# A change to a kernel

A Trainium2 kernel in Tile. Each change is traced through the code before it is run; then its result is given, and at the end why.

## The inputs

From the reference program:

~~~python
D_MODEL = 1024
BATCH = 1
SEQ = 256
DEPTH = 2
CTX_LEN = 256
GRID_W = 64
MLA_HEADS = 8
MLA_NOPE = 64
MLA_ROPE = 32
MLA_V = 64
MLA_QK = MLA_NOPE + MLA_ROPE
Q_LORA = 768
KV_LORA = 256
NA_HEADS = 8
NA_DIM = 64
NA_KH = 8
NA_KW = 16
D_FF = 4 * D_MODEL
N_BRANCH = 2
ROPE_BASE = 10000.0
ROPE_PAIRS = MLA_ROPE // 4
EPS = 1e-6
Q_BLOCK = 128
OFF_CQ = N_BRANCH * D_MODEL
OFF_CKV = OFF_CQ + Q_LORA
OFF_KR = OFF_CKV + KV_LORA
OFF_NA = OFF_KR + MLA_ROPE
IN_COLS = OFF_NA + 3 * NA_HEADS * NA_DIM
kernel_name = "hybrid_mla_natten_dit_trunk"
_drawn_inputs = setup_inputs
def setup_inputs(seed: int = 0) -> dict:
    key = jax.random.key(seed)
    ks = jax.random.split(key, 24)
    L = DEPTH
    gain = lambda k, n: 1.0 + _normal(k, (L, n), 0.1)
    return {
        "x": _normal(ks[0], (BATCH, SEQ, D_MODEL), 1.0),
        "c": _normal(ks[1], (BATCH, D_MODEL), 1.0),
        "ctx": _normal(ks[2], (BATCH, CTX_LEN, D_MODEL), 1.0),
        "c_ctx": _normal(ks[3], (D_MODEL,), 1.0),
        "w_ada": _normal(ks[4], (L, D_MODEL, 6 * D_MODEL), D_MODEL ** -0.5),
        "b_ada": _normal(ks[5], (L, 6 * D_MODEL), 0.02),
        "g_attn": gain(ks[6], D_MODEL),
        "w_in": _normal(ks[7], (L, D_MODEL, IN_COLS), D_MODEL ** -0.5),
        "g_qa": gain(ks[8], Q_LORA),
        "w_uq": _normal(ks[9], (L, Q_LORA, MLA_HEADS * MLA_QK), Q_LORA ** -0.5),
        "g_kva": gain(ks[10], KV_LORA),
        "w_ukv": _normal(ks[11], (L, KV_LORA, MLA_HEADS * (MLA_NOPE + MLA_V)), KV_LORA ** -0.5),
        "g_mla_q": gain(ks[12], MLA_QK),
        "g_mla_k": gain(ks[13], MLA_QK),
        "g_na_q": gain(ks[14], NA_DIM),
        "g_na_k": gain(ks[15], NA_DIM),
        "rpb": _normal(ks[16], (L, NA_HEADS, 2 * NA_KH - 1, 2 * NA_KW - 1), 0.1),
        "w_mla_o": _normal(ks[17], (L, MLA_HEADS * MLA_V, D_MODEL), (MLA_HEADS * MLA_V) ** -0.5),
        "w_na_o": _normal(ks[18], (L, NA_HEADS * NA_DIM, D_MODEL), (NA_HEADS * NA_DIM) ** -0.5),
        "w_out": _normal(ks[19], (L, D_MODEL, D_MODEL), D_MODEL ** -0.5),
        "g_mlp": gain(ks[20], D_MODEL),
        "w_ff1": _normal(ks[21], (L, D_MODEL, D_FF), D_MODEL ** -0.5),
        "w_ff2": _normal(ks[22], (L, D_FF, D_MODEL), D_FF ** -0.5),
    }
def setup_inputs(seed=0):
    import zlib
    import numpy as np
    out = dict(_drawn_inputs(seed))
    spreads = {}
    factors = {'g_attn': 3.37,
     'g_qa': 8.0,
     'g_kva': 3.461,
     'g_mla_q': 8.0,
     'g_mla_k': 8.0,
     'g_na_q': 8.0,
     'g_na_k': 8.0,
     'rpb': 8.0}
    for name, (base, spread) in spreads.items():
        noise = np.random.default_rng([zlib.crc32(name.encode()), seed]).standard_normal(out[name].shape)
        drawn = base * np.exp(spread * noise) if base else spread * noise
        out[name] = __import__('jax').numpy.asarray(drawn.astype(out[name].dtype))
    for name, factor in factors.items():
        out[name] = (out[name] * factor).astype(out[name].dtype)
    return out
~~~

## The kernel

This version passes the check below. Parts that the changes do not touch are left out, as marked.

~~~python
from contextlib import ExitStack, nullcontext
import concourse.bass as bass
import concourse.tile as tile
from concourse import mybir
from concourse._compat import with_exitstack
F32 = mybir.dt.float32
F32R = mybir.dt.float32r
AF = mybir.ActivationFunctionType
ALU = mybir.AluOpType
AX = mybir.AxisListType.X
D = 1024
KD = 8
DEPTH = 2
LC = 256
LX = 256
TT = LC + LX
GW = 64
ROWS = LX // GW
NH = 8
NOPE = 64
RD = 32
HD = 64
QK = NOPE + RD
QL = 768
KVL = 256
DFF = 4096
OFF_CQ = 2 * D
OFF_CKV = OFF_CQ + QL
OFF_KR = OFF_CKV + KVL
OFF_NA = OFF_KR + RD
RW = 31
RPB = 15 * RW
EPS = 1e-6
NRAW, NHL, NTMP = 5, 3, 5
NG0 = (6, 8)
CQ = ((0,1,2),(3,4,5),())
NSP = (4, 4, 4)
QSC = float(QK) ** -0.5
NSC = float(HD) ** -0.5
@with_exitstack
def trunk(ctx: ExitStack, tc, t):
    nc = tc.nc
    PSUM = bass.MemoryType.PSUM
    const = ctx.enter_context(tc.tile_pool(name="const", bufs=1))
    wp = ctx.enter_context(tc.tile_pool(name="w", bufs=1))
    act = ctx.enter_context(tc.tile_pool(name="act", bufs=1))
    sp = ctx.enter_context(tc.tile_pool(name="sp", bufs=1))
    pp = ctx.enter_context(tc.tile_pool(name="pp", bufs=1, space=PSUM))
    BANKS = {"A": 2, "B": 3, "C": 2, "D": 1}
    def ps(tag):
        return pp.tile([128, 512], F32, tag="ps" + tag, name="ps" + tag, bufs=BANKS[tag])
    cyc = [0]
    def psx():
        cyc[0] += 1
        return ps("ABCBABC"[cyc[0] % 7])
    ident = const.tile([128, 128], F32, name="ident")
    nc.sync.dma_start(out=ident, in_=t["ident"])
    rev = const.tile([128, 128], F32, name="rev")
    wmask = const.tile([128, GW], F32, name="wmask")
    ropec = const.tile([128, 2, 2, RD], F32, name="ropec")
    ropeq = const.tile([128, DEPTH, 2, 2, RD], F32, name="ropeq")
    gqr = const.tile([128, DEPTH, RD], F32, name="gqr")
    gkr = const.tile([128, DEPTH, RD], F32, name="gkr")
    gcm = const.tile([QK, DEPTH], F32, name="gcm")
    gcn = const.tile([128, DEPTH], F32, name="gcn")
    def bc(ap2d):
        return bass.AP(tensor=ap2d.tensor, offset=ap2d.offset, ap=[[0, 128]] + list(ap2d.ap))
    ones = const.tile([128, 4], F32, name="ones")
# ... lines 69 to 72 left out
    m32 = const.tile([128, 128], F32, name="m32")
    mhalf = const.tile([128, 1], F32, name="mhalf")
    nc.vector.memset(mhalf, -0.5)
    NPR = 48 + 8 + 8 + 6 + 2
    prow = [const.tile([NPR, 128], F32, name=f"prow{l}") for l in range(DEPTH)]
    crow = const.tile([16, 128], F32, name="crow")
    pT = const.tile([128, DEPTH, NPR], F32, name="pT")
    cT = const.tile([128, 16], F32, name="cT")
    xT_d = tc.dram_tile([128, KD, TT], F32, name="xT_d")
    g_d = tc.dram_tile([128, 16, TT], F32, name="g_d")
    def mm3(out, sh, sl, mh, ml, first, last):
        nc.tensor.matmul(out, sh, mh, start=first, stop=False)
        nc.tensor.matmul(out, sh, ml, start=False, stop=False)
        nc.tensor.matmul(out, sl, mh, start=False, stop=last)
    def raw_tile():
        return wp.tile([128, 1024], F32, tag="raw", name="raw", bufs=NRAW)
    def hl_tile():
        hi = wp.tile([128, 1024], F32R, tag="whi", name="whi", bufs=NHL)
        lo = wp.tile([128, 1024], F32R, tag="wlo", name="wlo", bufs=NHL)
        return hi, lo
    def v3(tl, k, n):
        return tl[:, : k * n].rearrange("p (k n) -> p k n", k=k)
    def wraw(w, k0, kc, c0, cols, alt=None):
        raw = v3(alt() if alt else raw_tile(), kc, cols)
        nc.sync.dma_start(
            out=raw,
            in_=w[k0 * 128:(k0 + kc) * 128, c0:c0 + cols].rearrange("(k p) f -> p k f", p=128),
        )
        return raw
    def wsplit(src, k, n):
        hi, lo = hl_tile()
        hi, lo = v3(hi, k, n), v3(lo, k, n)
        nc.scalar.activation(out=hi, in_=src, func=AF.Copy)
        nc.vector.tensor_tensor(out=lo, in0=src, in1=hi.bitcast(F32), op=ALU.subtract)
        return hi, lo
    def proj_a(w, k0, kc, f0, nf, moves, cols, evac, bank=None):
        mh, ml = moves
        N = cols.stop - cols.start
        per = 8 // kc
        for f in range(0, nf, per):
            raw = wraw(w, k0, kc, (f0 + f) * 128, per * 128)
            h, lo = wsplit(raw, kc, per * 128)
            for j in range(per):
                fs = slice(j * 128, (j + 1) * 128)
                o = (ps(bank[(f + j) % len(bank)]) if bank else psx())[:, :N]
                for k in range(kc):
                    mm3(o, h[:, k, fs], lo[:, k, fs], mh(k)[:, cols], ml(k)[:, cols], k == 0, k == kc - 1)
                evac(f + j, o)
                flush()
                step()
    def proj_tail(w, k0, fs, moves, halves, evac, hook):
        mh, ml = moves
        hl = [wsplit(wraw(w, k0, 8, f * 128, 128), 8, 128) for f in fs]
        for s_, c in halves:
            for i, (f, (h, lo)) in enumerate(zip(fs, hl)):
                o = psx()[:, :c.stop - c.start]
                for k in range(8):
                    hook(s_, i, k)
                    mm3(o, h[:, k], lo[:, k], mh(k)[:, c], ml(k)[:, c], k == 0, k == 7)
                evac(f, s_, c, o)
    side = []
    def step(n=1):
        while n and side:
            if next(side[0], side) is side:
                side.pop(0)
            else:
                n -= 1
    def rsqrt(dst, src):
        n = 1
        for d in src.shape[1:]:
            n *= d
        e = mhalf[:, 0:1].to_broadcast([128, n])
        return nc.gpsimd.tensor_tensor(out=dst, in0=src, in1=e, op=ALU.pow)
    silu = const.tile([128, KD, 32], F32, name="silu")
    modT = [const.tile([128, 48, 2], F32, name=f"modT{l}") for l in range(DEPTH)]
    A1 = [const.tile([128, KD, 2], F32, name=f"A1_{l}") for l in range(DEPTH)]
    A2 = [const.tile([128, KD, 2], F32, name=f"A2_{l}") for l in range(DEPTH)]
    G1 = [const.tile([128, KD, 2], F32, name=f"G1_{l}") for l in range(DEPTH)]
    def mod_use(l, j, f, n, m, zs=(0, 1)):
        if j in (1, 4):
            go = 48 if j == 1 else 56
            A = (A1 if j == 1 else A2)[l]
            nc.vector.scalar_tensor_tensor(
                out=A[:, f:f + n, zs[0]:zs[-1] + 1], in0=m, scalar=1.0,
                in1=pT[:, l, go + f:go + f + n].unsqueeze(2).to_broadcast([128, n, len(zs)]),
                op0=ALU.add, op1=ALU.mult)
        if j == 2:
            nc.vector.tensor_scalar(out=G1[l][:, f:f + n, zs[0]:zs[-1] + 1], in0=m, scalar1=0.5, scalar2=None, op0=ALU.mult)
    def ada_unit(l, j, f, bank="C", alt=None, defer=False, n=2):
        c0 = j * 8 + f
        o = ps(bank)
        for r in range(2):
            raw = wraw(t["w_ada"][l], r * 4, 4, c0 * 128, n * 128, alt)
# ... lines 166 to 172 left out
        s = sp.tile([128, 256], F32, tag="ada", name="ada", bufs=2)
        nc.scalar.activation(out=s[:, :n * 128], in_=o[:, :n * 128], func=AF.Copy)
        def second():
            o2 = ps(bank)
            for b in range(n):
                nc.tensor.transpose(o2[:, b * 128:(b + 1) * 128], s[:, b * 128:(b + 1) * 128], ident)
            m = modT[l][:, c0:c0 + n, :]
            nc.vector.tensor_reduce(
                out=m, in_=o2[:, :n * 128].rearrange("p (b g z) -> p b z g", b=n, g=4)[:, :, 0:2, :],
                op=ALU.add, axis=AX,
            )
            nc.vector.tensor_tensor(
                out=m, in0=m, in1=pT[:, l, c0:c0 + n].unsqueeze(2).to_broadcast([128, n, 2]), op=ALU.add)
            mod_use(l, j, f, n, m)
        if not defer:
            return second()
        ada_late.append(second)
    ada_late = []
    def ada_side(parts, acc):
        for l, j, zs in parts:
            accs = [acc(z) for z in zs]
            for k in range(KD):
                raw = wraw(t["w_ada"][l], k, 1, j * D, D)[:, 0]
                for z, tiles in zip(zs, accs):
                    sc = silu[:, k, z:z + 1]
                    c = 0
                    for a in tiles:
                        w = a.shape[-1]
                        if k == 0:
                            nc.vector.tensor_scalar(out=a, in0=raw[:, c:c + w], scalar1=sc, scalar2=None, op0=ALU.mult)
                        else:
                            nc.vector.scalar_tensor_tensor(out=a, in0=raw[:, c:c + w], scalar=sc, in1=a,
# ... lines 205 to 207 left out
            red = sp.tile([128, 64], F32, tag="red", name="red", bufs=2)
            for i, (z, tiles) in enumerate(zip(zs, accs)):
                c = 0
                for a in tiles:
                    for h in range(0, a.shape[-1], 512):
                        b = sp.tile([128, TT], F32, tag="tmp", name="ada", bufs=NTMP)
# ... lines 214 to 219 left out
            o = ps("C")
            nc.tensor.matmul(o[:, :32 * n], m32, red[:, :32 * n], start=True, stop=True)
            m = modT[l][:, j * 8:j * 8 + 8, zs[0]:zs[-1] + 1]
            for q in range(4):
                qs = slice(32 * q, 32 * q + 32)
                nc.vector.tensor_tensor(
                    out=m[qs], in0=o[qs, :32 * n].rearrange("p (z c q) -> p q c z", z=n, q=4)[:, q],
                    in1=pT[qs, l, j * 8:j * 8 + 8].unsqueeze(2).to_broadcast([32, 8, n]), op=ALU.add)
            mod_use(l, j, 0, 8, m, zs)
            yield
    def r_tok(acc, T, col):
        nt = T // 128
        o = ps("D")
        for i in range(nt):
            nc.tensor.matmul(o[:, i:i + 1], acc[:, i * 128:(i + 1) * 128], ones[:, col:col + 1],
                             start=True, stop=True)
        ms = sp.tile([128, 4], F32, tag="ms", name="ms", bufs=2)
        nc.vector.tensor_scalar(out=ms[:, :nt], in0=o[:, :nt], scalar1=EPS, scalar2=None, op0=ALU.add)
        r = sp.tile([128, 4], F32, tag="rt", name="rt", bufs=4)
        rsqrt(r[:, :nt], ms[:, :nt])
        return r
    def r_bcast(r, T, bank="D"):
        o = ps(bank)
        for i in range(T // 128):
            nc.tensor.matmul(o[:, i * 128:(i + 1) * 128], r[:, i:i + 1].to_broadcast([128, 128]), ident,
                             start=True, stop=True)
        return o
    def sumsq_k(acc, k, xT, cols):
        if k == 0:
            nc.scalar.activation(out=acc[:, cols], in_=xT[:, k, cols], func=AF.Square)
            return
        sq = sp.tile([128, TT], F32, tag="tmp", name="sq", bufs=NTMP)
        nc.scalar.activation(out=sq[:, cols], in_=xT[:, k, cols], func=AF.Square)
        nc.vector.tensor_tensor(out=acc[:, cols], in0=acc[:, cols], in1=sq[:, cols], op=ALU.add)
    def rms_a(acc, cols, bank, pin=False):
        n = (cols.stop - cols.start) // 128
        o = ps(bank)
        for i in range(n):
            mm = nc.tensor.matmul(o[:, 256 + i:257 + i], acc[:, cols.start + i * 128:cols.start + (i + 1) * 128],
                                  ones[:, 0:1], start=True, stop=True)
            if pin:
                tc.keep_in_program_order(mm)
        ms = sp.tile([128, 4], F32, tag="ms", name="ms", bufs=2)
        nc.vector.tensor_scalar(out=ms[:, :n], in0=o[:, 256:256 + n], scalar1=EPS, scalar2=None, op0=ALU.add)
        r = sp.tile([128, 4], F32, tag="rt", name="rt", bufs=4)
        rsqrt(r[:, :n], ms[:, :n])
        return o, r, n
    def rms_b(o, r, n, pin=False):
        for i in range(n):
            mm = nc.tensor.matmul(o[:, i * 128:(i + 1) * 128], r[:, i:i + 1].to_broadcast([128, 128]), ident,
                                  start=True, stop=True)
            if pin:
                tc.keep_in_program_order(mm)
        return o
    def norm_apply(k, xT, R, A, SH, hh, hl, streams, half=False):
        u = sp.tile([128, TT], F32, tag="tmp", name="u", bufs=NTMP)
        for s, c in streams:
            nc.vector.scalar_tensor_tensor(out=u[:, c], in0=xT[:, k, c], scalar=A[:, k, s:s + 1],
                                           in1=R[:, :c.stop - c.start] if half else R[:, c],
                                           op0=ALU.mult, op1=ALU.mult)
        for s, c in streams:
            nc.scalar.activation(out=hh[:, k, c], in_=u[:, c], func=AF.Identity, bias=SH[:, k, s:s + 1])
        for s, c in streams:
            nc.vector.scalar_tensor_tensor(out=hl[:, k, c], in0=u[:, c], scalar=SH[:, k, s:s + 1],
                                           in1=hh[:, k, c].bitcast(F32), op0=ALU.add, op1=ALU.subtract)
    def atile(tag, T=TT, dt=F32R, n=8):
        a = act.tile([128, 4096], dt, tag=tag, name=tag, bufs=2 if tag in "hG" else 1)
        return a[:, :n * T].rearrange("p (k n) -> p k n", k=n)
    def load_rows(l, eng):
        o = 0
        for src, n in ((t["b_ada"][l], 48), (t["g_attn"][l], 8), (t["g_mlp"][l], 8), (t["g_qa"][l], 6),
                       (t["g_kva"][l], 2)):
            eng.dma_start(out=prow[l][o:o + n, :], in_=src.rearrange("(r q) -> r q", q=128))
            o += n
    def rows_t(l):
        o = ps("D")
        nc.tensor.transpose(o[:, :NPR], prow[l], ident[:NPR, :NPR])
        nc.vector.tensor_copy(pT[:, l, :], o[:, :NPR])
    warm = const.tile([128, 1], F32, name="warm")
# ... lines 299 to 302 left out
    xpool = pre_ctx.enter_context(tc.tile_pool(name="pre", bufs=1))
    xT = xpool.tile([128, KD, TT], F32, name="xT")
    gcm2 = const.tile([NOPE, DEPTH], F32, name="gcm2")
    gcn2 = const.tile([128, DEPTH], F32, name="gcn2")
    xrow = act.tile([128, 4096], F32, tag="G", name="xrow", bufs=2).rearrange("p (i d) -> p i d", i=4)
# ... lines 308 to 311 left out
    o = ps("D")
# ... lines 313 to 315 left out
    e = const.tile([128, 16], F32, name="e")
    nc.scalar.activation(out=e, in_=cT, func=AF.Exp, scale=-1.0)
    nc.vector.tensor_scalar(out=e, in0=e, scalar1=1.0, scalar2=None, op0=ALU.add)
    nc.vector.reciprocal(out=e, in_=e)
# ... lines 320 to 323 left out
    def block_sum():
        id4 = ident.rearrange("p (q i) -> p i q", q=4)
        nc.vector.tensor_reduce(out=m32[:, 0:32], in_=id4, op=ALU.add, axis=AX)
        nc.vector.tensor_copy(m32[:, 32:128].rearrange("p (q i) -> p q i", q=3),
                              m32[:, 0:32].unsqueeze(1).to_broadcast([128, 3, 32]))
# ... lines 329 to 341 left out
    def late_gains():
        keep, v = tc.keep_in_program_order, nc.vector
        keep(v.memset(gcm[NOPE:QK, :], 1.0))
        keep(v.tensor_scalar(out=gqr, in0=gqr, scalar1=QSC, scalar2=None, op0=ALU.mult))
        keep(v.scalar_tensor_tensor(out=gcm[0:NOPE], in0=gcm[0:NOPE], scalar=QSC, in1=gcm2, op0=ALU.mult, op1=ALU.mult))
        keep(v.scalar_tensor_tensor(out=gcn, in0=gcn, scalar=NSC, in1=gcn2, op0=ALU.mult, op1=ALU.mult))
        for l in range(DEPTH):
            keep(v.tensor_tensor(out=ropeq[:, l].rearrange("p a b d -> p (a b) d"),
                                 in0=ropec.rearrange("p a b d -> p (a b) d"),
                                 in1=gqr[:, l, :].unsqueeze(1).to_broadcast([128, 4, RD]), op=ALU.mult))
    def load_xT(k):
        o = ps("AABBBABB"[k])
        for i in range(4):
            nc.tensor.transpose(o[:, i * 128:(i + 1) * 128], xrow[:, i, k * 128:(k + 1) * 128], ident)
        if k % 2:
            nc.vector.tensor_copy(xT[:, k, :], o)
        else:
            nc.scalar.activation(out=xT[:, k, :], in_=o, func=AF.Copy)
    for k in range(KD):
        load_xT(k)
    ss0 = const.tile([128, 4], F32, name="ss0")
    for i in range(4):
        junk = xpool.tile([128, D], F32, tag="junk", name="junk", bufs=1)
        nc.scalar.activation(out=junk, in_=xrow[:, i], func=AF.Square, accum_out=ss0[:, i:i + 1])
    nc.vector.tensor_scalar(out=ss0, in0=ss0, scalar1=1.0 / D, scalar2=EPS, op0=ALU.mult, op1=ALU.add)
    r0 = sp.tile([128, 4], F32, tag="rt", name="rt", bufs=4)
    rsqrt(r0, ss0)
    R0p = r_bcast(r0, TT, "A")
    R0 = sp.tile([128, TT], F32, tag="acc", name="R0", bufs=2)
    nc.vector.tensor_copy(R0, R0p)
    spare = act.tile([128, 6144], F32, tag="M", name="spare", bufs=1).rearrange("p (i n) -> p i n", i=6)
    nalt = [0]
    def alt():
        nalt[0] += 1
        return spare[:, nalt[0] % 6]
    both = [(0, slice(0, LC)), (1, slice(LC, TT))]
    nxt = []
    def flush():
        while ada_late:
            ada_late.pop(0)()
    for l in range(DEPTH):
        last = l == DEPTH - 1
# ... lines 384 to 386 left out
        TQ = c_q.stop - c_q.start
# ... lines 388 to 390 left out
        SH1, SH2, GT2 = modT[l][:, 0:8, :], modT[l][:, 24:32, :], modT[l][:, 40:48, :]
        hh, hl = nxt[:2] if l else (atile("h"), atile("h"))
        groups = ((0, 1), (1, 1), (2, 2), (4, 2), (6, 2))
        def ada2(gi):
            if gi < len(groups):
                k, n = groups[gi]
                ada_unit(0, 1, k, "C", alt, True, n)
                ada_unit(0, 0, k, "D", alt, True, n)
                flush()
# ... lines 400 to 418 left out
        nc.sync.dma_start(out=xT_d, in_=xT)
        def ckv_pair(pair, outs, hook=None):
            n = 0
            for wh, wl, ks in ckv_w:
                for j, k in enumerate(ks):
                    if hook:
                        hook(k)
                    for o, tk in zip(outs, pair):
                        cs = slice(tk * 128, (tk + 1) * 128)
                        mm3(o[:, :KVL + RD], hh[:, k, cs], hl[:, k, cs], wh[:, j], wl[:, j], k == 0, k == KD - 1)
        def ckv_load(i):
            kc = (3, 3, 2)[i]
            h, lo = wsplit(wraw(w_in, 3 * i, kc, OFF_CKV, KVL + RD), kc, KVL + RD)
            return h, lo, list(range(3 * i, 3 * i + kc))
        def ckv_hook(k):
            if k == 4:
                nxt.append(rms_a(nxt[2], both[1][1], "C", True))
            if k == 7:
                nxt[3](1, rms_b(*nxt[4], True))
# ... lines 438 to 443 left out
        ap = ap_ctx.enter_context(tc.tile_pool(name=f"attn{l}", bufs=1))
        ch, cl = atile("G"), atile("G")
        def lat_evac(f, g, src, cols, acc, first):
            n = cols.stop - cols.start
            sq = acc if first else sp.tile([128, TT], F32, tag="tmp", name="sq", bufs=NTMP)
            nc.scalar.activation(out=sq[:, :n], in_=src, func=AF.Square)
            if not first:
                nc.vector.tensor_tensor(out=acc[:, :n], in0=acc[:, :n], in1=sq[:, :n], op=ALU.add)
            nc.scalar.activation(out=ch[:, f, cols], in_=src, func=AF.Copy, scale=g)
            nc.vector.scalar_tensor_tensor(out=cl[:, f, cols], in0=src, scalar=g,
                                           in1=ch[:, f, cols].bitcast(F32), op0=ALU.mult, op1=ALU.subtract)
        mqk = act.tile([128, 6144], F32, tag="M", name="mqk", bufs=1)
        mqk = mqk.rearrange("p (t h d) -> p t h d", t=8, h=NH)
        mq, mk = mqk[:, 0:4], mqk[:, 4:8]
        mv = ap.tile([128, 4, NH, HD], F32, tag="v", name="mv", bufs=1)
        kr = ap.tile([128, 4, RD], F32, tag="kr", name="kr", bufs=1)
        krs = ap.tile([128, 4], F32, tag="krs", name="krs", bufs=1)
        turn = [0]
        def proj_b(load, nk, act_h, act_l, toks, N, evac, banks=None):
            tiles = [load(i) for i in range(nk)]
            total = sum(len(x[2]) for x in tiles)
# ... lines 465 to 483 left out
        H = lambda k: hh[:, k]
        Lo = lambda k: hl[:, k]
        def loader(w, k0, c0, W, kper, kc):
            def f(i):
                raw = wraw(w, k0 + i * kper, kper, c0, W)
                h, lo = wsplit(raw, kper, W)
                return h, lo, list(range(i * kper, (i + 1) * kper))
            return f
        def small(tag, n=8, bufs=4):
            return sp.tile([128, n], F32, tag=tag, name=tag, bufs=bufs)
        def sqt():
            return sp.tile([128, TT], F32, tag="tmp", name="sq", bufs=NTMP)
        def head_ss(dst, src, n, dim, scale=1.0):
            sq = sqt()[:, :n * dim].rearrange("p (h d) -> p h d", h=n)
            nc.scalar.activation(out=sq, in_=src, func=AF.Square, scale=scale)
            nc.vector.tensor_reduce(out=dst, in_=sq, op=ALU.add, axis=AX)
        def fin_r(dst, ss, dim):
            nc.gpsimd.tensor_scalar(out=ss, in0=ss, scalar1=1.0 / dim, scalar2=EPS, op0=ALU.mult, op1=ALU.add)
            rsqrt(dst, ss)
        def hstat(name):
            return ap.tile([128, 4, NH], F32, name=name)
        def rope(z, tab, lt, n):
            a = sp.tile([128, 256], F32, tag="ro", name="ro", bufs=2)[:, :n * RD].rearrange("p (h d) -> p h d", h=n)
            b = sp.tile([128, 256], F32, tag="ro", name="ro", bufs=2)[:, :n * RD].rearrange("p (h d) -> p h d", h=n)
            cs = tab[:, lt, 0, :].unsqueeze(1).to_broadcast([128, n, RD])
            sn = tab[:, lt, 1, :].unsqueeze(1).to_broadcast([128, n, RD])
            nc.gpsimd.tensor_tensor(out=a, in0=z, in1=cs, op=ALU.mult)
            nc.gpsimd.tensor_tensor(out=b, in0=z, in1=sn, op=ALU.mult)
            zz, aa, bb = (x.rearrange("p h (a b d) -> p h a b d", a=2, b=2) for x in (z, a, b))
            for i in range(2):
                nc.gpsimd.tensor_tensor(out=zz[:, :, :, i], in0=aa[:, :, :, i], in1=bb[:, :, :, 1 - i], op=ALU.add)
        kvss = ap.tile([128, 4], F32, name="kvss")
        ckt = {}
        def ckv_evac(tk, o):
            z = sp.tile([128, TT], F32, tag="tmp", name="ckt", bufs=NTMP)
# ... lines 519 to 538 left out
        accq = sp.tile([128, TT], F32, tag="acc", name="accq", bufs=2)
# ... lines 540 to 556 left out
        rk = ap.tile([128, 4], F32, name="rk")
        fin_r(rk, kvss, KVL)
        def gate_evac(f, o):
            g = sp.tile([128, TT], F32, tag="tmp", name="g", bufs=NTMP)
            nc.scalar.activation(out=g[:, :TQ], in_=o, func=AF.Tanh, scale=0.5)
            nc.scalar.dma_start(out=g_d[:, f, :TQ], in_=g[:, :TQ])
        ngate = [0]
        def gates(n, bank="A"):
            for _ in range(n):
                f = ngate[0]
                proj_a(w_in, 0, KD, f, 1, (H, Lo), c_q, lambda _, o: gate_evac(f, o), bank)
                ngate[0] += 1
        if l == 0:
            block_sum()
            side.append(ada_side(((0, 2, (0, 1)),), lambda z: [ap.tile([128, TT], F32, tag="P", name="ada", bufs=4)
# ... lines 572 to 576 left out
        def q_stat(tk):
            fin_r(qrs[:, tk, :], qrs[:, tk, :], QK)
            nc.gpsimd.tensor_scalar(out=qrs[:, tk, :], in0=qrs[:, tk, :], scalar1=rq[:, tk - q0:tk - q0 + 1],
                                    scalar2=0.0, op0=ALU.mult, op1=ALU.add)
        def q_fin(tk):
            z = mq[:, tk, :, NOPE:QK]
            if tk >= 2:
                rope(z, ropeq[:, l], tk - 2, NH)
            else:
                nc.gpsimd.tensor_tensor(out=z, in0=z, in1=gqr[:, l, :].unsqueeze(1).to_broadcast([128, NH, RD]),
                                        op=ALU.mult)
        def k_stat(tk):
            ss = krr[:, tk, :]
            nc.gpsimd.tensor_scalar(out=ss, in0=ss, scalar1=krs[:, tk:tk + 1], scalar2=0.0, op0=ALU.add, op1=ALU.add)
            fin_r(krr[:, tk, :], ss, QK)
            nc.gpsimd.tensor_scalar(out=krz[:, tk, :], in0=krr[:, tk, :], scalar1=rk[:, tk:tk + 1], scalar2=0.0,
                                    op0=ALU.mult, op1=ALU.add)
        for h0, n in ((0, 3), (3, 3), (6, 2)):
            def evac(tk, o):
                dst = mq[:, tk, h0:h0 + n, :]
                nc.scalar.activation(out=dst, in_=o.rearrange("p (h d) -> p h d", h=n), func=AF.Copy)
                head_ss(qrs[:, tk, h0:h0 + n], dst, n, QK, rq[:, tk - q0:tk - q0 + 1])
                if h0 == 6:
                    q_stat(tk)
                if tk % 2:
                    step()
            proj_b(loader(t["w_uq"][l], 0, h0 * QK, n * QK, 3, 2), 2, lambda k: ch[:, k], lambda k: cl[:, k],
                   list(range(q0, 4)), n * QK, evac)
        for hf in range(2):
            def evac(tk, o):
                hs = slice(hf * 4, (hf + 1) * 4)
                src = o.rearrange("p (h d) -> p h d", h=4)
                rs = rk[:, tk:tk + 1]
                dst = mk[:, tk, hs, 0:NOPE]
                nc.vector.tensor_copy(dst, src[:, :, 0:NOPE])
                nc.scalar.activation(out=mv[:, tk, hs, :], in_=src[:, :, NOPE:128], func=AF.Copy, scale=rs)
                head_ss(krr[:, tk, hs], dst, 4, NOPE, rs)
                if hf == 1:
                    k_stat(tk)
                if tk % 2:
                    step()
            proj_b(loader(t["w_ukv"][l], 0, hf * 512, 512, 2, 1), 1, lambda k: ch[:, 6 + k], lambda k: cl[:, 6 + k],
                   [0, 1, 2, 3], 512, evac)
        def k_fin(tk):
            z = mk[:, tk, :, 0:NOPE]
            nc.gpsimd.tensor_tensor(out=z, in0=z, in1=krz[:, tk, :].unsqueeze(2).to_broadcast([128, NH, NOPE]),
                                    op=ALU.mult)
            nc.gpsimd.tensor_tensor(out=mk[:, tk, :, NOPE:QK], in0=kr[:, tk, :].unsqueeze(1).to_broadcast([128, NH, RD]),
                                    in1=krr[:, tk, :].unsqueeze(2).to_broadcast([128, NH, RD]), op=ALU.mult)
# ... lines 626 to 631 left out
        def qk_tile(n=TT):
            tag = "qk" if n == TT else "qq"
            return ap.tile([128, n], F32R, tag=tag, name="qk", bufs=8 if not last else 4)
        def split_ps(hi, lo, src, g=None):
            if g is None:
                nc.scalar.activation(out=hi, in_=src, func=AF.Copy)
                nc.vector.tensor_tensor(out=lo, in0=src, in1=hi.bitcast(F32), op=ALU.subtract)
            else:
                nc.scalar.activation(out=hi, in_=src, func=AF.Copy, scale=g)
                nc.vector.scalar_tensor_tensor(out=lo, in0=src, scalar=g, in1=hi.bitcast(F32),
                                               op0=ALU.mult, op1=ALU.subtract)
        def prep_mla(h):
            o = ps("C")
            for tk in range(q0, 4):
                nc.tensor.transpose(o[:QK, tk * 128:(tk + 1) * 128], mq[:, tk, h, :], ident)
            qh, ql = qk_tile(TQ), qk_tile(TQ)
            split_ps(qh[:QK], ql[:QK], o[:QK, c_q], gcm[:, l:l + 1])
            o = ps("C")
            for tk in range(4):
                nc.tensor.transpose(o[:QK, tk * 128:(tk + 1) * 128], mk[:, tk, h, :], ident)
            kh, kl = qk_tile(), qk_tile()
            split_ps(kh[:QK, :], kl[:QK, :], o[:QK, :])
            return qh, ql, kh, kl, h
        def score_mla(o, p, tk, K):
            qh, ql, kh, kl, _ = p
            cs = slice((tk - q0) * 128, (tk - q0 + 1) * 128)
            mm3(o, qh[:QK, cs], ql[:QK, cs], kh[:QK, :K], kl[:QK, :K], True, True)
        def prep_na(hp):
# ... lines 660 to 671 left out
            for h in (2 * hp, 2 * hp + 1):
                bias = ap.tile([128, 2, ROWS, GW], F32, tag="bias", name="bias", bufs=3 + l)
# ... lines 674 to 683 left out
        def softmax(tiles, K):
# ... lines 685 to 692 left out
            for (o, b), nm in zip(tiles, nms):
                pt = ap.tile([128, TT], F32, tag="P", name="P", bufs=4)
# ... lines 695 to 703 left out
        def soft(p, toks, K):
            P = []
            for tk in toks:
                o = ps("B")[:, :K]
                score_mla(o, p, tk, K)
                nm = small("nm", 1)
                nc.vector.tensor_reduce(out=nm, in_=o, op=ALU.max, axis=AX, negate=True)
                pt = ap.tile([128, TT], F32, tag="P", name="P", bufs=4)
                s = small("sm", 1)
# ... lines 713 to 715 left out
                nm = nm2
                nc.scalar.activation(out=pt[:, :K], in_=o, func=AF.Exp, bias=nm, scale=sc, accum_out=s)
                ri = small("ri", 1)
                nc.vector.reciprocal(out=ri, in_=s)
                nc.vector.tensor_scalar(out=pt[:, :K], in0=pt[:, :K], scalar1=ri, scalar2=None, op0=ALU.mult)
                P.append(pt)
            return flip(P, K, ident)
        def flip(P, K, perm):
            out = []
            for kp in range(K // 256):
# ... lines 726 to 730 left out
                pT_ = ap.tile([128, 2, 256], F32, tag="PT", name="PT", bufs=4)
                if kp == 0:
                    nc.scalar.activation(out=pT_, in_=o.rearrange("p (a n) -> p a n", a=2), func=AF.Copy)
                else:
                    nc.vector.tensor_copy(pT_, o.rearrange("p (a n) -> p a n", a=2))
                out.append(pT_)
            return out
        groups = ([] if last else [([0, 1], LC, 0)]) + [([2, 3], TT, 1)]
        def mix(yo, st, K, vsel, hp, ta, tb):
            oc = slice(st * 256, (st + 1) * 256)
            nkt = K // 128
            for kt in reversed(range(nkt)):
                for z, tr in ((1, tb), (0, ta)):
                    lead = z == 1 and kt == nkt - 1
                    with nullcontext() if lead else tc.high_priority(2000):
                        mm = nc.tensor.matmul(
                            yo[z * 64:(z + 1) * 64, oc], vsel(kt, 2 * hp + z), tr[kt // 2][:, kt % 2, :],
                            start=kt == nkt - 1, stop=kt == 0, tile_position=(0, z * 64))
                    if not lead:
                        tc.keep_in_program_order(mm)
        def attend_mla(vsel, ev):
            nxt = prep_mla(0)
            for hp in range(NH // 2):
                pa = nxt
                pb = prep_mla(2 * hp + 1)
                yo = ps("D")
                for gi, (toks, K, st) in enumerate(groups):
                    ta = soft(pa, toks, K)
                    if gi == len(groups) - 1 and hp < NH // 2 - 1:
                        nxt = prep_mla(2 * hp + 2)
                    tb = soft(pb, toks, K)
                    mix(yo, st, K, vsel, hp, ta, tb)
                ev(hp, yo[:, c_q])
        def attend_na(vsel, ev):
            nxt = prep_na(0)
            for hp in range(NH // 2):
                qh, ql, kh, kl, biases = nxt
                yo = ps("D")
                def scores(os, tk, K, head):
                    cs = slice((tk - q0) * 128, (tk - q0 + 1) * 128)
                    for n, (q_, k_) in enumerate(((qh, kl), (ql, kh), (qh, kh))):
                        for z in (1, 0):
                            zs = slice(z * HD, (z + 1) * HD)
                            lead = head and n == 0 and z
                            with nullcontext() if lead else tc.high_priority(2000):
                                mm = nc.tensor.matmul(os[z], q_[zs, cs], k_[zs, :K], start=n == 0, stop=n == 2)
                            if not lead:
                                tc.keep_in_program_order(mm)
                for gi, (toks, K, st) in enumerate(groups):
                    P = [[], []]
                    if K == LC:
# ... lines 782 to 784 left out
                        for i, tk in enumerate(toks):
                            for z, pt in enumerate(softmax([(b[:, i * LC:(i + 1) * LC], None) for b in banks], K)):
                                P[z].append(pt)
                    else:
                        for tk in toks:
                            banks = [ps("B"), ps("B")]
                            scores(banks, tk, K, True)
                            bs = [b[:, tk - 2].rearrange("p i j -> p (i j)") for b in biases]
                            for z, pt in enumerate(softmax(list(zip(banks, bs)), K)):
                                P[z].append(pt)
                    if gi == len(groups) - 1 and hp < NH // 2 - 1:
                        nxt = prep_na(hp + 1)
                    ta, tb = (flip(p, K, rev) for p in P)
                    mix(yo, st, K, vsel, hp, ta, tb)
                ev(hp, yo[:, c_q])
        yv = act.tile([128, 4096], F32, tag="G", name="yv", bufs=2)
        y1 = yv[:, :2048].rearrange("p (k n) -> p k n", k=4)
        nv = yv[:, 2048:].rearrange("p (t n) -> p t n", t=4)
        def ev_y1(hp, o):
            nc.scalar.activation(out=y1[:, hp, c_q], in_=o, func=AF.Copy)
        attend_mla(lambda kt, h: mv[:, kt, h, :], ev_y1)
        nqk = act.tile([128, 4096], F32, tag="G", name="nqk", bufs=2).rearrange("p (t n) -> p t n", t=8)
        nrs = ap.tile([128, 8, NH], F32, name="nrs")
        def chunk_na(part, half, toks):
            def evac(tk, o):
                cs = slice(half * 256, (half + 1) * 256)
                if part == 2:
                    nc.scalar.activation(out=nv[:, tk, cs], in_=o, func=AF.Copy)
                    return
                i = 4 * part + tk
                nc.scalar.activation(out=nqk[:, i, cs], in_=o, func=AF.Copy)
                head_ss(nrs[:, i, half * 4:half * 4 + 4], nqk[:, i, cs].rearrange("p (h d) -> p h d", h=4), 4, HD)
                if half == 1:
                    fin_r(nrs[:, i, :], nrs[:, i, :], HD)
                    z = nqk[:, i, :].rearrange("p (h d) -> p h d", h=NH)
                    nc.gpsimd.tensor_tensor(out=z, in0=z, in1=nrs[:, i, :].unsqueeze(2).to_broadcast([128, NH, HD]),
                                            op=ALU.mult)
            proj_b(loader(w_in, 0, OFF_NA + part * 512 + half * 256, 256, 4, 8), 2, H, Lo, toks, 256, evac, "one")
            if (part, half) in ((0, 1), (2, 0), (2, 1)):
                step(2)
        if l == 0:
            av = []
            def acc_v(z):
                if z == 0:
                    av[:] = [ap.tile([128, 2, D], F32, tag="v", name="ada", bufs=1)]
                return [av[0][:, z]]
            side.append(ada_side(((0, 4, (0, 1)), (0, 3, (0, 1))), acc_v))
        for part in (1, 0, 2):
            for half in range(2):
                chunk_na(part, half, list(range(q0, 4)) if part == 0 else [0, 1, 2, 3])
        ym = act.tile([128, 6144], F32R, tag="M", name="ym", bufs=1).rearrange("p (z k n) -> p z k n", z=3, k=4)
        nc.scalar.activation(out=ym[:, 2, :, c_q], in_=y1[:, :, c_q], func=AF.Copy)
        def ev_y2(hp, o):
            nc.scalar.activation(out=ym[:, 0, hp, c_q], in_=o, func=AF.Copy)
            nc.vector.tensor_tensor(out=ym[:, 1, hp, c_q], in0=o, in1=ym[:, 0, hp, c_q].bitcast(F32), op=ALU.subtract)
        attend_na(lambda kt, h: nv[:, kt, h * HD:(h + 1) * HD], ev_y2)
        gates(16 - ngate[0])
        step(99)
        ap_ctx.close()
        po_ctx = ExitStack()
        po = po_ctx.enter_context(tc.tile_pool(name=f"post{l}", bufs=1))
        xT = po.tile([128, KD, TQ], F32, name="xT")
        gh, gl = atile("h", TQ), atile("h", TQ)
        y1l = po.tile([128, 8 * TQ], F32R, tag="fl", name="y1l", bufs=1)[:, :2048].rearrange("p (k n) -> p k n", k=4)
        for k in range(4):
            nc.vector.tensor_tensor(out=y1l[:, k, c_q], in0=y1[:, k, c_q], in1=ym[:, 2, k, c_q].bitcast(F32),
                                    op=ALU.subtract)
        wa, wb = t["w_mla_o"][l], t["w_na_o"][l]
        ys = ((lambda k: ym[:, 2, k, c_q], lambda k: y1l[:, k, c_q]), (lambda k: ym[:, 0, k, c_q], lambda k: ym[:, 1, k, c_q]))
        def acc_g(z):
            return [po.tile([128, 2, D], F32, tag="gx", name="ada", bufs=2)[:, 0]]
        def gate_load(f):
            g = po.tile([128, 2, 2, TQ], F32, tag="gx", name="g2", bufs=2 if l == 0 else 3)
            for b in range(2):
                nc.scalar.dma_start(out=g[:, b], in_=g_d[:, 8 * b + f:8 * b + f + 2, :TQ])
            return g
        g2s = [gate_load(0), gate_load(2)]
        for f in range(0, 8, 2):
            if f == 4:
                nc.scalar.dma_start(out=xT, in_=xT_d[:, :, c_q])
            g2f = g2s[f // 2]
            wab = [wsplit(wraw(w_, 0, 4, f * 128, 256), 4, 256) for w_ in (wa, wb)]
            for j in range(2):
                zs = [None, None]
                fs = slice(j * 128, (j + 1) * 128)
                g2 = g2f[:, :, j]
                for b in (0, 1):
                    (h, lo), (yh, yl) = wab[b], ys[b]
                    o = psx()[:, :TQ]
                    for k in range(4):
                        mm3(o, h[:, k, fs], lo[:, k, fs], yh(k), yl(k), k == 0, k == 3)
# ... lines 876 to 879 left out
                eng = nc.vector if f + j >= 6 else nc.gpsimd
                m = sp.tile([128, TT], F32, tag="tmp", name="m", bufs=NTMP)
                eng.tensor_tensor(out=m[:, :TQ], in0=g2[:, 0], in1=g2[:, 1], op=ALU.add)
                nc.scalar.activation(out=gh[:, f + j, :], in_=m[:, :TQ], func=AF.Copy)
                eng.tensor_tensor(out=gl[:, f + j, :], in0=m[:, :TQ], in1=gh[:, f + j, :].bitcast(F32),
                                  op=ALU.subtract)
                step()
            if f < 4:
                g2s.append(gate_load(f + 4))
        streams = [(1, slice(0, LX))] if last else both
        loc = slice(0, TQ)
        def res_one(gate, f, s_, c, o):
            nc.vector.scalar_tensor_tensor(out=xT[:, f, c], in0=o, scalar=gate[:, f, s_:s_ + 1],
                                           in1=xT[:, f, c], op0=ALU.mult, op1=ALU.add)
        def res_add(gate, then=None):
            def f_(f, o):
                for s_, c in streams:
                    res_one(gate, f, s_, c, o[:, c])
                if then:
                    then(f, loc)
            return f_
        def last_product(w, k0, moves, gate, acc, then):
            sq = lambda f, c: sumsq_k(acc, f, xT, c)
            def ev(f, s_, c, o):
                res_one(gate, f, s_, c, o)
                sq(f, c)
            if last:
                proj_a(w, k0, KD, 0, 8, moves, loc, res_add(gate, sq))
                return [rms_b(*rms_a(acc, loc, "D"))]
            Rs = []
            def hook(s_, i, k):
                if (s_, i, k) == (1, 1, 0):
                    Rs.append(rms_a(acc, both[0][1], "D", True))
                if (s_, i, k) == (1, 1, 5):
                    then(rms_b(*Rs[0], True))
            proj_a(w, k0, KD, 0, 6, moves, loc, res_add(gate, sq))
            proj_tail(w, k0, (6, 7), moves, both, ev, hook)
            return acc
        if l == 0:
            rows_t(1)
        mh, ml = atile("G", TQ), atile("G", TQ)
        def norm_2(i, R):
            for k in range(KD):
                norm_apply(k, xT, R, A2[l], SH2, mh, ml, [streams[i]], True)
        acc2 = sp.tile([128, TT], F32, tag="acc", name="acc", bufs=2)
        Rs = last_product(t["w_out"][l], 0, (lambda k: gh[:, k], lambda k: gl[:, k]), G1[l], acc2,
                          lambda R: norm_2(0, R))
        if last:
            norm_2(0, Rs[0])
        R2 = []
        def ff1_hook(f):
            if f == 1:
                R2.append(rms_a(Rs, both[1][1], "C", True))
            if f == 2:
                norm_2(1, rms_b(*R2[0], True))
        def ff1(g):
            if g % 2 == 0:
                ah, al = atile("h", TQ), atile("h", TQ)
            else:
                ah = act.tile([128, 4096], F32R, tag="M", name="fa", bufs=1)[:, :8 * TQ].rearrange("p (k n) -> p k n", k=8)
                al = po.tile([128, 8 * TQ], F32R, tag="fl", name="fl", bufs=1).rearrange("p (k n) -> p k n", k=8)
            def ev(f, o):
                r = sp.tile([128, TT], F32, tag="tmp", name="r", bufs=NTMP)
                nc.scalar.activation(out=r[:, :TQ], in_=o, func=AF.Relu)
                s = sp.tile([128, TT], F32, tag="tmp", name="s", bufs=NTMP)
                nc.vector.tensor_tensor(out=s[:, :TQ], in0=r[:, :TQ], in1=r[:, :TQ], op=ALU.mult)
                nc.scalar.activation(out=ah[:, f, :], in_=s[:, :TQ], func=AF.Copy)
                nc.gpsimd.tensor_tensor(out=al[:, f, :], in0=s[:, :TQ], in1=ah[:, f, :].bitcast(F32), op=ALU.subtract)
            n0 = 0
            if g == 0 and not last:
                n0 = 3
                hls = [wsplit(wraw(t["w_ff1"][l], 0, KD, f * 128, 128), KD, 128) for f in range(n0)]
                os = [psx() for _ in range(n0)]
                for s_, c in both:
                    for f, (o, (h, lo)) in enumerate(zip(os, hls)):
                        if s_ == 0:
                            ff1_hook(f)
                        for k in range(KD):
                            mm3(o[:, c], h[:, k], lo[:, k], mh[:, k, c], ml[:, k, c], k == 0, k == KD - 1)
                for f, o in enumerate(os):
                    ev(f, o)
                    step()
            proj_a(t["w_ff1"][l], 0, KD, g * 8 + n0, 8 - n0, (lambda k: mh[:, k], lambda k: ml[:, k]), loc,
                   lambda f, o: ev(f + n0, o),
                   "BCCD" if last else None)
            return ah, al
        def ff2(g, a):
            if g == 3:
                acc = sp.tile([128, TT], F32, tag="acc", name="acc", bufs=2)
                nh = [atile("h"), atile("h")]
                def norm_1(i, R):
                    for k in range(KD):
                        norm_apply(k, xT, R, A1[1], modT[1][:, 0:8], *nh, [both[i]], True)
                acc = last_product(t["w_ff2"][l], g * 8, (lambda k: a[0][:, k], lambda k: a[1][:, k]), GT2, acc,
                                   lambda R: norm_1(0, R))
                nxt.extend((*nh, acc, norm_1))
                return
            proj_a(t["w_ff2"][l], g * 8, 8, 0, 8, (lambda k: a[0][:, k], lambda k: a[1][:, k]), loc, res_add(GT2))
            step(4)
        if last:
            yo = [[ps(b) for b in "AB"] for _ in range(2)]
            xtok = po.tile([128, 2, D], F32, name="xtok")
            g2row = po.tile([128, D], F32, name="g2row")
        def to_tokens():
            for f in range(0, KD, 2):
                o = ps("C")
                for j in range(2):
                    for i in range(2):
                        nc.tensor.transpose(o[:, i * 256 + j * 128:i * 256 + (j + 1) * 128],
                                            xT[:, f + j, i * 128:(i + 1) * 128], ident)
                nc.scalar.activation(out=xtok[:, :, f * 128:(f + 2) * 128],
                                     in_=o.rearrange("p (i n) -> p i n", i=2), func=AF.Copy)
            for h in range(2):
                o = ps("C")
                for f in range(4):
                    nc.tensor.matmul(o[:, f * 128:(f + 1) * 128], GT2[:, h * 4 + f, 1:2].to_broadcast([128, 128]), ident,
                                     start=True, stop=True)
                nc.vector.tensor_copy(g2row[:, h * 512:(h + 1) * 512], o)
        def ff2_tok(g, a):
            for k in range(8):
                raw = wraw(t["w_ff2"][l], g * 8 + k, 1, 0, D)
                wh, wl = wsplit(raw, 1, D)
                first, end = g == 0 and k == 0, g == 3 and k == 7
                for i in range(2):
                    ts = slice(i * 128, (i + 1) * 128)
                    for j in range(2):
                        js = slice(j * 512, (j + 1) * 512)
                        mm3(yo[i][j], a[0][:, k, ts], a[1][:, k, ts], wh[:, 0, js], wl[:, 0, js], first, end)
                        if end:
                            xo = po.tile([128, 512], F32, tag="xo", name="xo", bufs=4)
# ... lines 1010 to 1012 left out
        if l == 0:
            side.append(ada_side(((0, 5, (0, 1)), (1, 1, (0, 1)), (1, 0, (0, 1)), (1, 2, (1,)), (1, 4, (1,)),
                                  (1, 3, (1,)), (1, 5, (1,))), acc_g))
        second = ff2_tok if last else ff2
        prev = ff1(0)
        if last:
            to_tokens()
        for g in range(1, 4):
# ... lines 1021 to 1028 left out
_INS = ["x", "c", "ctx", "c_ctx", "w_ada", "b_ada", "g_attn", "w_in", "g_qa", "w_uq", "g_kva", "w_ukv",
        "g_mla_q", "g_mla_k", "g_na_q", "g_na_k", "rpb", "w_mla_o", "w_na_o", "w_out", "g_mlp", "w_ff1", "w_ff2"]
def _consts():
    import numpy as np
    pairs = RD // 4
    inv = (np.float32(10000.0) ** (-np.arange(pairs, dtype=np.float32) / np.float32(pairs))).astype(np.float32)
    tok = np.arange(LX)
    ar = (tok // GW).astype(np.float32)[:, None] * inv
    ac = (tok % GW).astype(np.float32)[:, None] * inv
    cr, sr, cc, sc = (f(a).astype(np.float32) for a in (ar, ac) for f in (np.cos, np.sin))
    C = np.concatenate([cr, cr, cc, cc], 1)
    S = np.concatenate([sr, -sr, sc, -sc], 1)
    rope = np.stack([C, S], 1).reshape(2, 128, 2, RD).transpose(1, 0, 2, 3)
    col = np.arange(GW)
    st = np.clip(col - 8, 0, GW - 16)
    ok = (col[None, :] >= st[:, None]) & (col[None, :] < st[:, None] + 16)
    m = np.where(ok, np.float32(0), np.float32(-1e30)).astype(np.float32)[::-1]
    z = np.zeros((GW, GW), np.float32)
# ... lines 1047 to 1053 left out
def kernel(**inputs):
# ... lines 1055 to 1063 left out
    for name, a in src.items():
        arrays[f"in_{name}_dram"] = a
        t[name] = nc.dram_tensor(f"in_{name}_dram", a.shape, _mybir.dt.from_np(a.dtype), kind="ExternalInput").ap()
    t["out"] = nc.dram_tensor("out_0_dram", (1, LX, D), F32, kind="ExternalOutput").ap()
# ... lines 1068 to 1072 left out
~~~

## The check

Each version is built for the chip and then run in the instruction-level simulator with its race detector on. The run must end, and the outputs must be finite and agree with the reference within bounds. A version can fail by a data race, a semaphore race, a deadlock, NaN or inf, wrong values, a read of memory that it has not written, or a refusal by the build. The simulator fills memory that was never written with NaN and refuses most reads of bytes that still belong to an earlier tile. Tile gives a tile its slot at its first write; tiles of one tag take their slots in the order in which the code first writes them, while other ready work may be reordered; a deadlock over slots is found when the kernel is built. The race detector takes semaphore waits and drains, with what follows from them, as order. Queue order serves between TensorE's matmuls and transposes, except in the row-tile case below; on another engine it does not order a compute instruction's write after an earlier compute instruction's read, whatever the distance. It also counts as data races, when nothing orders them, two engines on one PSUM bank and 32-partition quadrant, reads included; two matmuls from different row tiles of one tiling mode into one bank and quadrant; and two Pool instructions in which different Q7 cores both read or both write the same 16 partitions, the cores being counted from each operand's start partition. A wait on an engine's compute instruction covers its earlier compute instructions. Most reads of SBUF or PSUM bytes last written under another tensor's name are refused, padding included.

## Change 1, to the kernel above

~~~diff
--- before.py
+++ after.py
@@ -105,7 +105,7 @@
         nc.scalar.activation(out=hi, in_=src, func=AF.Copy)
         nc.vector.tensor_tensor(out=lo, in0=src, in1=hi.bitcast(F32), op=ALU.subtract)
         return hi, lo
-    def proj_a(w, k0, kc, f0, nf, moves, cols, evac, bank=None):
+    def proj_a(w, k0, kc, f0, nf, moves, cols, evac, bank=None, hook=None):
         mh, ml = moves
         N = cols.stop - cols.start
         per = 8 // kc
@@ -116,6 +116,8 @@
                 fs = slice(j * 128, (j + 1) * 128)
                 o = (ps(bank[(f + j) % len(bank)]) if bank else psx())[:, :N]
                 for k in range(kc):
+                    if hook:
+                        hook(f + j, k)
                     mm3(o, h[:, k, fs], lo[:, k, fs], mh(k)[:, cols], ml(k)[:, cols], k == 0, k == kc - 1)
                 evac(f + j, o)
                 flush()
@@ -904,8 +906,8 @@
                 res_one(gate, f, s_, c, o)
                 sq(f, c)
             if last:
-                proj_a(w, k0, KD, 0, 8, moves, loc, res_add(gate, sq))
-                return [rms_b(*rms_a(acc, loc, "D"))]
+                proj_a(w, k0, KD, 0, 8, moves, loc, res_add(gate, lambda f, c: (then(f), sq(f, c))))
+                return acc
             Rs = []
             def hook(s_, i, k):
                 if (s_, i, k) == (1, 1, 0):
@@ -917,21 +919,35 @@
             return acc
         if l == 0:
             rows_t(1)
-        mh, ml = atile("G", TQ), atile("G", TQ)
+        NM = TQ + 2 * l
+        mh, ml = atile("G", NM), atile("G", NM)
+        R2s = sp.tile([128, TQ], F32, tag="acc", name="R2s", bufs=2) if last else None
+        if last:
+            shift = SH2[:, :, 1:2].to_broadcast([128, KD, 2])
+            nc.scalar.activation(out=mh[:, :, TQ:NM], in_=shift, func=AF.Copy)
+            nc.vector.tensor_tensor(out=ml[:, :, TQ:NM], in0=shift, in1=mh[:, :, TQ:NM].bitcast(F32), op=ALU.subtract)
+        def gained(k):
+            g = A2[l][:, k, 1:2]
+            nc.scalar.activation(out=mh[:, k, loc], in_=xT[:, k], func=AF.Copy, scale=g)
+            nc.vector.scalar_tensor_tensor(out=ml[:, k, loc], in0=xT[:, k], scalar=g, in1=mh[:, k, loc].bitcast(F32),
+                                           op0=ALU.mult, op1=ALU.subtract)
         def norm_2(i, R):
             for k in range(KD):
                 norm_apply(k, xT, R, A2[l], SH2, mh, ml, [streams[i]], True)
         acc2 = sp.tile([128, TT], F32, tag="acc", name="acc", bufs=2)
         Rs = last_product(t["w_out"][l], 0, (lambda k: gh[:, k], lambda k: gl[:, k]), G1[l], acc2,
-                          lambda R: norm_2(0, R))
-        if last:
-            norm_2(0, Rs[0])
+                          gained if last else lambda R: norm_2(0, R))
         R2 = []
         def ff1_hook(f):
             if f == 1:
                 R2.append(rms_a(Rs, both[1][1], "C", True))
             if f == 2:
                 norm_2(1, rms_b(*R2[0], True))
+        def rms_hook(f, k):
+            if (f, k) == (1, 0):
+                R2.append(rms_a(Rs, loc, "D", True))
+            if (f, k) == (1, 5):
+                nc.vector.tensor_copy(R2s, rms_b(*R2[0], True)[:, :TQ])
         def ff1(g):
             if g % 2 == 0:
                 ah, al = atile("h", TQ), atile("h", TQ)
@@ -940,7 +956,13 @@
                 al = po.tile([128, 8 * TQ], F32R, tag="fl", name="fl", bufs=1).rearrange("p (k n) -> p k n", k=8)
             def ev(f, o):
                 r = sp.tile([128, TT], F32, tag="tmp", name="r", bufs=NTMP)
-                nc.scalar.activation(out=r[:, :TQ], in_=o, func=AF.Relu)
+                if last:
+                    b = sp.tile([128, 1], F32, tag="sh", name="sh", bufs=4)
+                    nc.vector.tensor_copy(b, o[:, TQ:TQ + 1])
+                    nc.vector.tensor_tensor(out=r[:, :TQ], in0=o[:, loc], in1=R2s, op=ALU.mult)
+                    nc.scalar.activation(out=r[:, :TQ], in_=r[:, :TQ], func=AF.Relu, bias=b)
+                else:
+                    nc.scalar.activation(out=r[:, :TQ], in_=o, func=AF.Relu)
                 s = sp.tile([128, TT], F32, tag="tmp", name="s", bufs=NTMP)
                 nc.vector.tensor_tensor(out=s[:, :TQ], in0=r[:, :TQ], in1=r[:, :TQ], op=ALU.mult)
                 nc.scalar.activation(out=ah[:, f, :], in_=s[:, :TQ], func=AF.Copy)
@@ -959,9 +981,9 @@
                 for f, o in enumerate(os):
                     ev(f, o)
                     step()
-            proj_a(t["w_ff1"][l], 0, KD, g * 8 + n0, 8 - n0, (lambda k: mh[:, k], lambda k: ml[:, k]), loc,
+            proj_a(t["w_ff1"][l], 0, KD, g * 8 + n0, 8 - n0, (lambda k: mh[:, k], lambda k: ml[:, k]), slice(0, NM),
                    lambda f, o: ev(f + n0, o),
-                   "BCCD" if last else None)
+                   "BCCD" if last else None, rms_hook if last and g == 0 else None)
             return ah, al
         def ff2(g, a):
             if g == 3:
~~~

### Trace

1. The diff, hunk by hunk.
 - `proj_a` gains `hook=None` and calls `hook(f + j, k)` before each `mm3`.
 - `last_product` in the last layer: `then(f)` runs per block, and `acc` is returned in place of the `rms_b` bank.
 - Norm setup: `NM = TQ + 2 * l`, `mh`/`ml` (tag "G") widen to NM, new `R2s` (tag "acc"), two shift columns written, `gained` added, the call of `norm_2(0, Rs[0])` removed, `rms_hook` added (PSUM tag "D").
 - `ev` in `ff1`: the last layer copies column TQ to `b` (tag "sh"), multiplies by `R2s`, then applies Relu with the bias.
 - The final `proj_a` of `ff1` takes `slice(0, NM)` and, for `last and g == 0`, `rms_hook`.

2. Shapes. In layer 1, TQ = 256, so NM = 258 and `atile` takes 8 x 258 = 2064 of 4096 elements. In layer 0, NM = TQ = 512, exactly 4096 elements. A matmul output of 258 fp32 columns is 1032 bytes, inside the 2 KiB bank that the Trainium skill's PSUM page sets as the limit of one matmul output. Column 256 exists in `o[:, :N]`, since N = 258. The sizes hold.

3. Who writes the shift columns? `mh[:, :, TQ:NM]` comes from ScalarE and `ml[:, :, TQ:NM]` from VectorE, both reading `SH2[:, :, 1:2]` of layer 1. That is chunk j = 3 of `modT[1]`, index 1, produced by the layer 0 side entry `(1, 3, (1,))`. `mod_use` does nothing for j = 3, and the printed write of `m` covers zs[0] = 1. `A2[1]` index 1 comes from `(1, 4, (1,))`. The source names are right.

4. Does `gained(k)` read a finished `xT[:, k]`? `res_add` runs `res_one` for stream 1 over columns 0 to 255 and then calls `then(f, loc)`. The lambda calls `gained(f)` and then `sumsq_k`. For f = 0, 3 and 7, block f of `xT` has just been updated, and blocks f of `mh` and `ml` are written at columns 0..255. The VectorE instruction takes `xT`, a [128,1] scalar and `mh`, all in SBUF and all starting at partition 0. With the shift columns, every byte of `mh` and `ml` that the matmuls read is written. Tile derives the waits from these accesses.

5. Is the algebra sound? The old activations were x·A·R + SH, with R one value per token. The new product gives W(xA) in columns 0..255 and W·SH in column 256; `ev` forms R·W(xA) + W·SH before Relu. The broadcast R from `rms_b` holds r[token] on all partitions, which matches the output layout of features on partitions and tokens along the free axis. The formula is equivalent, provided `R2s` holds R.

6. PSUM bank "D": is it free for the hook? With `"BCCD"`, per = 8 // 8 = 1 and j = 0 only: f = 0 takes B, f = 1 and f = 2 take C, f = 3 takes D. The hook at (1, 0) opens D, writes columns 256 and 257, then at (1, 5) writes columns 0..255, and VectorE copies them out. Block f = 3 asks for D later in the code. Its slot waits for the copy. No circular wait is visible there.

7. Slots of tag "acc", two of them: `R2s` is created by `sp.tile` before `acc2`, but its first write is the copy in `rms_hook`. `acc2` is first written by the Square of `sumsq_k` at f = 0 of `w_out`. So the writes come as `acc2`, then `R2s`, and `R2s` would follow `accq` of this layer in its slot. `accq` belongs to the attention phase. The order of creation does no harm by itself.

8. When is `R2s` written relative to its readers? The only writer is
 `if (f, k) == (1, 5): nc.vector.tensor_copy(R2s, rms_b(*R2[0], True)[:, :TQ])`.
 The readers are in `ev`: `nc.vector.tensor_tensor(out=r[:, :TQ], in0=o[:, loc], in1=R2s, op=ALU.mult)`. Running `proj_a` by hand for g = 0 in the last layer, where n0 = 0:
 - f = 0: hooks (0, 0) to (0, 7), none matches; eight `mm3`; then `evac(0, o)`, which calls `ev(0, o)` and reads `R2s`.
 - f = 1: hook (1, 0) appends `rms_a`; hook (1, 5) writes `R2s`; `evac(1, o)` reads it.
 - f = 7: no hook action; `evac(7, o)` reads it.
 So the read at f = 0 stands in the code before the only write.

9. Can anything defer `ev(0)`? The lambda `lambda f, o: ev(f + n0, o)` calls `ev` at once. `flush()` runs only `ada_late`, after the evac. `step()` advances side generators and touches no `R2s`. The special `n0 = 3` branch, which evacuates after its hooks, requires `not last`. Nothing defers it.

10. Can the scheduler reverse the two? Tile records dependences in the traced order, so a read before a write is at most a write-after-read: the copy would have to follow the read of f = 0. No read-after-write edge to the f = 1 copy can exist. Nor does another tile supply the bytes: `acc2` and `accq` are different tiles of the same tag. At that read `R2s` has no first write, hence no slot of its own, and any bytes beneath it are unwritten or belong to an earlier "acc" tile such as `accq`. That read is certain on every schedule.

11. Remaining places. The bias `b` is VectorE PSUM to SBUF, [128,1], then an SBUF pointer for ScalarE; it has four slots. The Relu runs in place on `r` across two engines, which are ordered by the data dependence. The multiply has one PSUM input and one SBUF input, within the PSUM page's limit of one PSUM tensor input for VectorE. For g = 1 to 3, `R2s` has been written. No further fault appears here.

12. Weighing: one fault, met in every run, at block 0 of `ff1(0)` in layer 1. The kind expected is a read of a tile before its first write, either over never-written bytes or over those of an earlier "acc" tile. The builder might refuse a tile without a slot earlier, or NaN might be named, but the primary forecast is the unwritten read.

Verdict before the run: it reads memory that it has not written, or goes out of bounds (chance of passing: 3 in 100).

### Result

The version read memory that it had not written, or went out of bounds.

~~~text
RuntimeError: Attempt to read data for sbuf tensor R2s_11193 (id: 1710) accessed memory that's potentially conflicting with
  - accq_8041 (line 541, id: 1236)
~~~

## Trying a fix

Steps 8 to 10 found it: `R2s_11193` is the tile that `ev(0, o)` reads before `rms_hook` writes it at (1, 5), and `accq_8041` is the earlier "acc" tile. The repair must hold block 0's evacuation until that copy, keeping the hook's place.

~~~diff
--- before.py
+++ after.py
@@ -982,6 +982,12 @@
                     ev(f, o)
                     step()
+            held = []
+            def ev_held(f, o):
+                held.append((f + n0, o))
+                if not (last and g == 0 and f == 0):
+                    while held:
+                        ev(*held.pop(0))
             proj_a(t["w_ff1"][l], 0, KD, g * 8 + n0, 8 - n0, (lambda k: mh[:, k], lambda k: ml[:, k]), slice(0, NM),
-                   lambda f, o: ev(f + n0, o),
+                   ev_held,
                    "BCCD" if last else None, rms_hook if last and g == 0 else None)
             return ah, al
~~~

Block 0 is now evacuated after block 1's matmuls, so both reads of `R2s` follow its copy in the code and get a wait on it. The held result keeps one of three "B" banks; block 1 takes "C" and the hook takes "D", so no slot waits on a later one. Other blocks keep their order. A second fault hidden behind the first read, in the split shift columns or the values, is the remaining risk, and a small one. Chance of passing: 88 in 100.

The patched version passed the check.

The run confirms that evacuating block 0 after the copy cures the fault; the patched version was not run on a chip. In the code `held` places that evacuation after all eight steps of block 1, where directly after the copy at (1, 5) would do. The forecast's "both reads" counts blocks 0 and 1 alone; `ff1(0)` makes eight. The run tests the other hunks only together.

## Why change 1 failed

The deciding rule, that a tile must be written before it is read and that most reads of bytes last written under another tensor's name are refused, comes from the check. Before the change `norm_2(0, Rs[0])` put the factor into `mh` and `ml` ahead of `ff1`, so `ev` read only its product.

By the code and the message, a chip would be harmed (not run): the first 128 hidden features would be scaled by what `accq` left in those bytes instead of the reciprocal root.

The trace in hindsight. Step 8 decided it, by running the blocks by hand. Steps 9 and 10 closed the escapes of deferral and reordering.

Step 10's "has no first write, hence no slot of its own" follows the check's rule that a tile gets its slot at its first write. The message adds that the read still went to a placed address, one that overlaps `accq`.

The result thus names the bytes beneath, left open in step 10, and agrees with step 7. It also settles step 12's doubts: the build did not refuse, and NaN was not what was reported. Step 3 rests partly on `ada_side`, of which some lines are left out. The trace named no second fault, and the patched version showed none.

To carry over. When a change moves a factor from before a product into its evacuation and computes that factor in a hook inside the same loop, run the first iteration by hand: every block whose evacuation stands in the code before the hook's write reads the factor's tile unwritten.
